# A change to a kernel

A Trainium2 kernel in Tile. Each change is traced through the code before it is run; then its result is given, and at the end why.

## The inputs

From the reference program:

~~~python
D_MODEL = 2048
BATCH = 1
SEQ = 256
DEPTH = 1
CHUNK = 64
N_MIXERS = 2
EPS = 1e-6
GLA_HEADS = 4
GLA_KEY_WIDTH = D_MODEL // 2
GLA_VAL_WIDTH = D_MODEL
GLA_DK = GLA_KEY_WIDTH // GLA_HEADS
GLA_DV = GLA_VAL_WIDTH // GLA_HEADS
GLA_GATE_RANK = 16
GLA_GATE_TEMP = 16.0
GLA_IN_WIDTH = 2 * GLA_KEY_WIDTH + 2 * GLA_VAL_WIDTH + GLA_GATE_RANK
S5_WIDTH = D_MODEL // 2
S5_GROUP = 16
S5_GROUPS = S5_WIDTH // S5_GROUP
S5_STATE = 64
S5_DT_MIN = 1e-3
S5_DT_MAX = 1e-1
S5_EIG_CLIP = -1e-4
MLP_HIDDEN = 4 * D_MODEL
kernel_name = "hybrid_gla_s5_stream_block"
~~~

The reference program's inputs, by name, type and shape:

~~~text
x: float32 [1, 256, 2048]
gla_norm: float32 [1, 2048]
gla_w_in: float32 [1, 2048, 6160]
gla_w_gate_up: float32 [1, 16, 1024]
gla_b_gate: float32 [1, 1024]
gla_o_norm: float32 [1, 512]
gla_w_out: float32 [1, 2048, 2048]
s5_norm: float32 [0, 2048]
s5_w_in: float32 [0, 2048, 1024]
s5_lam_re: float32 [0, 64, 64]
s5_lam_im: float32 [0, 64, 64]
s5_log_dt: float32 [0, 64]
s5_b_re: float32 [0, 64, 64, 16]
s5_b_im: float32 [0, 64, 64, 16]
s5_c_re: float32 [0, 64, 16, 64]
s5_c_im: float32 [0, 64, 16, 64]
s5_d: float32 [0, 1024]
s5_w_out: float32 [0, 1024, 4096]
mlp_norm: float32 [1, 2048]
mlp_w_up: float32 [1, 2048, 8192]
mlp_w_down: float32 [1, 8192, 2048]
final_norm: float32 [2048]
~~~

## The kernel

This version passes the check below. Parts that the changes do not touch are left out, as marked.

~~~python
from collections import deque
from contextlib import ExitStack, contextmanager
import concourse.bass as bass
import concourse.tile as tile
from concourse import mybir
from concourse._compat import with_exitstack
from concourse.masks import make_identity
F32 = mybir.dt.float32
F32R = mybir.dt.float32r
AF = mybir.ActivationFunctionType
ALU = mybir.AluOpType
P = 128
T = 256
NT = T // P
D = 2048
KT = D // P
HEADS = 4
DK = 256
DV = 512
KEYW = HEADS * DK
RANK = 16
CHUNK = 64
GATE_TEMP = 16.0
HID = 8192
EPS = 1e-6
G = 1024
GT = 512
WMAX = G + RANK
SLOT = 1088
WRAP = 16
ROW = 320
CUT = 12
OFF = 48
EVEN = (5, 6)
MR = 2 * GT
ROUNDS = HID // MR
WARM = 8
FINE = 3
@with_exitstack
def tile_gla_mlp(ctx, tc, x, xt, cols, w_vg, w_in, w_gate, w_out, w_up, w_down, final_norm, out):
    nc = tc.nc
    const = ctx.enter_context(tc.tile_pool(name="const", bufs=1))
    big = ctx.enter_context(tc.tile_pool(name="big", bufs=2))
    mid = ctx.enter_context(tc.tile_pool(name="mid", bufs=1))
    wpool = ctx.enter_context(tc.tile_pool(name="wpool", bufs=5))
    tmp = ctx.enter_context(tc.tile_pool(name="tmp", bufs=2))
    st = ctx.enter_context(tc.tile_pool(name="st", bufs=3))
    psum = ctx.enter_context(tc.tile_pool(name="psum", bufs=1, space=bass.MemoryType.PSUM))
    acc_free, aux_free = deque(range(6)), deque([6, 7])
    def psum_bank(i, name="acc"):
        return psum.tile([P, 512], F32, tag=f"b{i}", name=name)
    def acc_banks(n):
        acc_free.rotate(-n)
        return [psum_bank(acc_free[k - n]) for k in range(n)]
    def aux_bank():
        aux_free.rotate(-1)
        return psum_bank(aux_free[-1], "aux")
    side = deque()
    def pump(n=1):
        with tc.issue_after(last_hi[0].ins), tc.issue_after(last_lo[0].ins):
            for _ in range(n):
                if side:
                    side.popleft()()
    def flush():
        while side:
            side.popleft()()
    last_mm, newest, ordered = [None], [None], [False]
    last_load, last_hi, last_lo, last_sum, last_end = [None], [None], [None], [None], [None]
    def copy_hi(to, raw):
        with ExitStack() as order:
            if last_end[0]:
                order.enter_context(tc.issue_after(last_end[0]))
            if ordered[0]:
                order.enter_context(tc.issue_after(last_hi[0].ins))
            last_hi[0] = nc.scalar.copy(to, raw)
    def slots():
        return [wpool.tile([P, SLOT], F32R, tag=i, name=i) for i in ("hi", "lo")]
    def parts(raw, n, to, pieces=None):
        hi, lo = to
        for s in (slice(*p) for p in pieces or [(0, n)]):
            copy_hi(hi[:, s], raw[:, s])
            with ExitStack() as order:
                if last_sum[0]:
                    order.enter_context(tc.issue_after(last_sum[0]))
                last_lo[0] = nc.vector.tensor_tensor(lo[:, s], raw[:, s], hi[:, s].bitcast(F32), op=ALU.subtract)
        return hi, lo
    n_raw = [None]
    def raw_tile():
        if n_raw[0] is not None:
            n_raw[0] += 1
            if n_raw[0] % 7 == 0:
                return wpool.tile([P, G], F32, tag="more", name="raw", bufs=1)
        return wpool.tile([P, WMAX], F32, tag="raw", name="raw", bufs=6)
    def weights(src, n, pieces=None, room=None, gap=None):
        to = room or slots()
        raw = raw_tile()
        loads, pieces = pieces or ([(0, n)], [(0, n)])
        for s in (slice(*p) for p in loads):
            dst = raw[:, s]
            if len(src.shape) == 3:
                dst = dst.rearrange("p (i c) -> p i c", i=2)
                with ExitStack() as order:
                    if n_raw[0] == 7:
                        order.enter_context(tc.issue_after(last_load[0].ins))
                    last_load[0] = nc.sync.dma_start(out=dst, in_=src)
                between = SLOT - OFF - 2 * GT if gap else 0
                to = [a[:, OFF - between : OFF + 2 * GT + between].rearrange("p (i c) -> p i c", i=2)[:, :, between:] for a in to]
                copy_hi(to[0], dst)
                with ExitStack() as order:
                    if last_sum[0]:
                        order.enter_context(tc.issue_after(last_sum[0]))
                    last_lo[0] = nc.vector.tensor_tensor(to[1], dst, to[0].bitcast(F32), op=ALU.subtract)
                return to
            else:
                last_load[0] = (nc.sync if last_load[0] else nc.scalar).dma_start(out=dst, in_=src[:, s])
        return parts(raw, n, to, pieces)
    def halves(o, x, w, first, last):
        n = w.shape[-1]
        for c in range(0, n, T) if n % T == 0 else (0,):
            m = slice(c, c + T) if n % T == 0 else slice(0, n)
            nc.tensor.matmul(o[:, m], x, w[:, m], start=first and c == 0, stop=last, skip_group_check=True)
    def natural(row, source, n, cuts, pumps=1, ahead=None, order=range(KT)):
        acc = acc_banks(NT * len(cuts))
        acc = [acc[t * len(cuts) : (t + 1) * len(cuts)] for t in range(NT)]
        for step, kt in enumerate(order):
            wh, wl = weights(source(kt), n, ahead and ahead(kt))
            terms = lambda t: [(row(kt, t)[x], (wh, wl)[y]) for x, y in ((0, 0), (0, 1), (1, 0))]
            if ahead and step == 0:
                for c, (lo, hi) in enumerate(cuts):
                    for i in (0, 2, 1):
                        for t in range(NT):
                            s, w = terms(t)[i]
                            halves(acc[t][c], s, w[:, lo:hi], i == 0, False)
            else:
                odd = [c for c, (lo, hi) in enumerate(cuts) if (hi - lo) % T]
                for group in ([c for c in range(len(cuts)) if c not in odd], odd):
                    for t in range(NT):
                        for i, (s, w) in enumerate(terms(t)):
                            for c in group:
                                lo, hi = cuts[c]
                                halves(acc[t][c], s, w[:, lo:hi], step == 0 and i == 0, step == KT - 1 and i == 2)
            if step < KT - 1:
                pump(pumps)
        return acc
    def pair_of(w, kp, c0, even):
        return weights(w[2 * kp * P : 2 * (kp + 1) * P, c0 : c0 + GT].rearrange("(i p) c -> p i c", p=P), 2 * GT, gap=kp in even)
    def turned(row, w, c0, even=(0,), acc=None):
        acc = acc or acc_banks(GT // P // 2)
        for kp in range(KT // 2):
            wh, wl = pair_of(w, kp, c0, even)
            for i in range(2):
                kt = 2 * kp + i
                ah, al = row(kt)
                for j in range(GT // P):
                    s = slice(j * P, (j + 1) * P)
                    o = acc[j // 2][:, j % 2 * T : (j % 2 + 1) * T]
                    for n, (u, m) in enumerate(((wh, ah), (wh, al), (wl, ah))):
                        nc.tensor.matmul(
                            o, u[:, i, s], m, start=kt == 0 and n == 0 and j % 2 == 0,
                            stop=kt == KT - 1 and n == 2, skip_group_check=True,
                        )
                if kt < KT - 1:
                    pump()
        return acc
    HALF = [(0, 512), (512, 1024)]
    def even_at(a, b):
        order = [kt for kt in range(KT) if kt not in EVEN]
        order.insert(a, EVEN[0])
        order.insert(b, EVEN[1])
        return order
    def rows(w, c0, n=G, r0=0):
        return lambda kt: w[r0 + kt * P : r0 + (kt + 1) * P, c0 : c0 + n]
    colt = const.tile([P, 44], F32, name="colt")
    nc.scalar.dma_start(out=colt, in_=cols)
    g1 = lambda kt: colt[:, kt : kt + 1]
    g2 = lambda kt: colt[:, KT + kt : KT + kt + 1]
    go = lambda i: colt[:, 2 * KT + i : 2 * KT + i + 1]
    bg = lambda i: colt[:, 2 * KT + 4 + i : 2 * KT + 5 + i]
    ones = const.tile([P, P], F32, name="ones")
    nc.vector.memset(ones, 1.0)
    warm = aux_bank()
    for _ in range(WARM):
        nc.tensor.matmul(warm[:, :P], ones, ones, start=True, stop=True)
    one = const.tile([P, 1], F32, name="one")
    nc.scalar.copy(one, ones[:, :1])
    ident = const.tile([P, P], F32, name="ident")
    make_identity(nc, ident)
    mhalf = const.tile([P, 33], F32, name="mhalf")[:, :1]
    nc.gpsimd.memset(mhalf, -0.5)
    zz = big.tile([P, 2, 8, T], F32, tag="C", name="zz")
    kab = big.tile([P, 2, 8, T], F32, tag="C", name="kab")
    xs = [
        [
            big.tile([P, n * ROW + 64], F32R, tag=k + i, name="x" + k, bufs=1)[:, OFF : OFF + n * ROW].rearrange("p (k t) -> p k t", t=ROW)
            for i in "hl"
        ]
        for k, n in (("A", CUT), ("E", KT - CUT))
    ]
    def x_row(kt, lo, hi):
        return [a[:, kt - CUT * (kt >= CUT), lo:hi] for a in xs[kt >= CUT]]
    stream_x = lambda kt: x_row(kt, WRAP, WRAP + T)
    xe_gt = mid.tile([P, 4 * T], F32R, tag="ee", name="xe_gt")
    xe = xe_gt[:, : 2 * T].rearrange("p (i k s) -> p i k s", i=2, k=2)
    def plain_x(kt, t):
        return x_row(kt, t * P, (t + 1) * P)
    def row_x(kt, t):
        if kt in EVEN and t == 0:
            return [xe[:, i, EVEN.index(kt)] for i in range(2)]
        return plain_x(kt, t)
    def wrap_input(part, lo, hi):
        h, l = (a[:, lo:hi] for a in xs[part])
        nc.scalar.copy(h[:, :, T : T + WRAP], h[:, :, :WRAP].bitcast(F32))
        nc.vector.tensor_copy(l[:, :, T : T + WRAP], l[:, :, :WRAP].bitcast(F32))
    def from_bank(dst, bank):
        b = bank.rearrange("p (i t) -> p i t", i=2)
        nc.scalar.copy(dst[:, :, WRAP:T], b[:, :, : T - WRAP])
        nc.vector.tensor_copy(dst[:, :, :WRAP], b[:, :, T - WRAP :])
    xv = xt.rearrange("p (kt t) -> p kt t", t=T)
# ... lines 219 to 237 left out
    def split_input(kt):
        if kt == KT - 1:
            wrap_input(0, 0, CUT)
        h, l = x_row(kt, 0, T)
        nc.scalar.activation(h, xr[:, kt, :], AF.Copy, scale=g1(kt))
        nc.vector.scalar_tensor_tensor(l, xr[:, kt, :], g1(kt), h.bitcast(F32), op0=ALU.mult, op1=ALU.subtract)
        if kt in EVEN:
            i = EVEN.index(kt)
            nc.scalar.copy(xe[:, 0, i], h[:, :P].bitcast(F32))
            nc.vector.tensor_copy(xe[:, 1, i], l[:, :P].bitcast(F32))
    h = const.tile([P, NT, D], F32, name="h")
    GR = 64 + RANK
    wgu = mid.tile([GR, KEYW], F32, tag="db", name="wgu")
    wgs = mid.tile([GR, KEYW + 64], F32R, tag="qt", name="wgs")[:, OFF : OFF + KEYW]
    r1 = const.tile([P, NT], F32, name="r1")
    r1k = const.tile([P, NT], F32, name="r1k")
    def clear_gate():
        nc.gpsimd.memset(wgu, 0.0)
        nc.gpsimd.memset(gn, 0.0)
    def load_h(t, half):
        c = slice(half * G, (half + 1) * G)
        with tc.issue_after(last_load[0].ins):
            nc.sync.dma_start(out=h[:, t, c], in_=x[t * P : (t + 1) * P, c])
    def load_gate():
        for p in (0, 32, 64):
            with tc.issue_after(last_load[0].ins):
                nc.sync.dma_start(out=wgu[p : p + RANK, :], in_=w_gate)
    ms1 = st.tile([P, NT], F32, name="ms1")
    def rsqrt(dst, ms):
        nc.gpsimd.tensor_tensor(dst, ms, mhalf, op=ALU.pow)
    def token_ssq(t):
        nc.scalar.activation(
            kab[:, 0].rearrange("p b c -> p (b c)"), h[:, t, :], AF.Square,
            accum_out=ms1[:, t : t + 1],
        )
    def token_rsqrt():
        nc.vector.tensor_scalar(ms1, ms1, 1.0 / D, EPS, op0=ALU.mult, op1=ALU.add)
        for t in range(NT):
            rsqrt(r1[:, t : t + 1], ms1[:, t : t + 1])
        nc.vector.tensor_scalar(r1k, r1, DK ** -0.5, None, op0=ALU.mult)
    def split_gate():
        nc.scalar.copy(wgs, wgu)
        nc.vector.tensor_tensor(wgs[64:GR, :], wgu[64:GR, :], wgs[64:GR, :].bitcast(F32), op=ALU.subtract)
# ... lines 281 to 284 left out
    vh = big.tile([P, NT, D], F32R, tag="B", name="vh")
    vl = big.tile([P, NT, D], F32R, tag="B", name="vl")
    gn = tmp.tile([P, NT, GR], F32, tag="t512", name="gn", bufs=1)
    def put_v(bank, n, t, c0):
        nc.scalar.activation(vh[:, t, c0 : c0 + n], bank[:, :n], AF.Copy, scale=r1[:, t : t + 1])
        nc.vector.scalar_tensor_tensor(
            vl[:, t, c0 : c0 + n], bank[:, :n], r1[:, t : t + 1],
            vh[:, t, c0 : c0 + n].bitcast(F32), op0=ALU.mult, op1=ALU.subtract,
        )
# ... lines 294 to 304 left out
    dq = const.tile([P, 8, 2], F32, name="dq")
# ... lines 306 to 309 left out
    def turn_gate():
        b = acc_banks(1)[0]
        for t in range(NT):
            nc.tensor.transpose(b[:GR, t * P : (t + 1) * P], gn[:, t, :], ident)
        nc.scalar.copy(gt, b[:GR, :T])
        m = slice(32, 32 + RANK)
        nc.vector.tensor_tensor(gt[m, :], b[m, :T], gt[m, :].bitcast(F32), op=ALU.subtract)
    def gate_logits(i):
        b = acc_banks(1)[0]
        for j in range(2):
            c = 2 * i + j
            nc.tensor.matmul(b[:, j * T : (j + 1) * T], wgs[:, c * P : (c + 1) * P], gt, start=True, stop=True)
        for j in range(2):
            c = 2 * i + j
            o = slice(c * T, (c + 1) * T)
            s = b[:, j * T : (j + 1) * T]
            nc.scalar.activation(z0[:, o], s, AF.Abs, bias=bg(c))
            nc.vector.tensor_scalar(z1[:, o], s, bg(c), 0.0, op0=ALU.add, op1=ALU.min)
    def part(i):
        return slice(i * KEYW, (i + 1) * KEYW), slice(4 * i, 4 * i + 4)
    def gate_exp():
        nc.scalar.activation(z0, z0, AF.Exp, scale=-1.0)
    def gate_ln():
        nc.scalar.activation(z0, z0, AF.Ln, bias=1.0)
    def gate_log(i):
        o, _ = part(i)
        nc.vector.tensor_tensor(z1[:, o], z1[:, o], z0[:, o], op=ALU.subtract)
    def gate_scan(c):
        for lo, hi, before in ((0, P, 0.0), (T - CHUNK, T, 0.0), (P, T - CHUNK, zz[:, 0, c, T - 1 :])):
            nc.vector.tensor_tensor_scan(
                zz[:, 0, c, lo:hi], ones[:, : hi - lo], zz[:, 1, c, lo:hi], before, op0=ALU.mult, op1=ALU.add
            )
    def gate_spans(i):
        _, c = part(i)
        end = z0c[:, c, 1:3, CHUNK - 1 :].to_broadcast([P, 4, 2, P])
        nc.vector.tensor_tensor(z1v[:, c], end, z0v[:, c], op=ALU.subtract)
    def gate_spans_even():
        nonlocal db
        db = mid.tile([P, 8, 2, CHUNK], F32, tag="db", name="db")
        end = z0c[:, :, 0::3, CHUNK - 1 :].to_broadcast([P, 8, 2, CHUNK])
        nc.vector.tensor_tensor(db, end, z0c[:, :, 0::3, :], op=ALU.subtract)
    def gate_decays():
        nc.scalar.activation(z1, z1, AF.Exp, scale=1.0 / GATE_TEMP)
    def gate_decays_even():
        nc.scalar.activation(db, db, AF.Exp, scale=1.0 / GATE_TEMP)
        nc.scalar.activation(dq, z0v[:, :, 1, CHUNK - 1 :: CHUNK], AF.Exp, scale=1.0 / GATE_TEMP)
# ... lines 356 to 364 left out
    def decay_k(c):
        kc = kab[:, 0, c].rearrange("p (b s) -> p b s", b=4)
        kb = kab[:, 1, c, :P].rearrange("p (b s) -> p b s", b=2)
        nc.vector.tensor_tensor(kb, kc[:, 0::3], db[:, c], op=ALU.mult)
        nc.vector.tensor_tensor(kab[:, 0, c], kab[:, 0, c], zz[:, 1, c], op=ALU.mult)
    for half in range(2):
        acc = turned(stream_x, w_in, KEYW + half * GT, even=(0,) if half else (2, 3), acc=None if half else [aux_bank(), aux_bank()])
        for b in range(2):
            c0 = 4 * half + 2 * b
            from_bank(kab[:, 0, c0 : c0 + 2], acc[b])
    side.extend([lambda c=c: decay_k(c) for c in range(8)])
    QW = T + 3 * CHUNK
    qt = mid.tile([P, 8, QW], F32, tag="qt", name="qt")
    def extend_q(c):
        nc.scalar.copy(qt[:, c, T : T + CHUNK], qt[:, c, CHUNK:P])
        nc.vector.tensor_tensor(
            qt[:, c, T + CHUNK :].rearrange("p (b s) -> p b s", b=2),
            qt[:, c, P:T].rearrange("p (b s) -> p b s", b=2),
            dq[:, c, :].unsqueeze(2).to_broadcast([P, 2, CHUNK]),
            op=ALU.mult,
        )
    for half in range(2):
        acc = turned(stream_x, w_in, half * GT, even=())
        for b in range(2):
            c0 = 4 * half + 2 * b
            from_bank(qt[:, c0 : c0 + 2], acc[b])
        side.extend([lambda c=c: extend_q(c) for c in range(4 * half, 4 * half + 4)])
    at = big.tile([P, 2, HEADS, 3 * P + 64], F32R, tag="C", name="at")
    ath, atl = ([at[:, i, hd, OFF : OFF + 3 * P] for hd in range(HEADS)] for i in range(2))
    def scores(hd, banks=None):
        ba, bb = banks or (aux_bank(), aux_bank())
        c0 = 2 * hd
        def mm(o, k, q):
            for c in range(2):
                nc.tensor.matmul(o, kab[:, k[0], c0 + c, k[1] : k[1] + P], q(qt[:, c0 + c]), start=c == 0, stop=c == 1)
        mm(bb[:, P:T], (1, 0), lambda q: q[:, :T].rearrange("p (b s) -> p b s", b=4)[:, 0::3])
        mm(ba[:, CHUNK:T], (0, 0), lambda q: q[:, T:])
        mm(bb[:, :P], (0, P), lambda q: q[:, P:T])
        a_h, a_l = ath[hd], atl[hd]
        first, last = slice(0, CHUNK), slice(CHUNK, P)
        for t, parts, b, src, dst, n in (
            (0, slice(0, P), ba, CHUNK, CHUNK, 3 * CHUNK),
            (0, first, bb, P, 0, CHUNK),
            (1, slice(0, P), bb, 0, T, CHUNK),
            (1, last, bb, T - CHUNK, T + CHUNK, CHUNK),
        ):
            o = slice(dst, dst + n)
            nc.scalar.activation(a_h[parts, o], b[parts, src : src + n], AF.Copy, scale=r1[parts, t : t + 1])
            nc.vector.scalar_tensor_tensor(
                a_l[parts, o], b[parts, src : src + n], r1[parts, t : t + 1], a_h[parts, o].bitcast(F32),
                op0=ALU.mult, op1=ALU.subtract,
            )
        for a in (a_h, a_l):
            nc.gpsimd.memset(a[last, :CHUNK].bitcast(F32), 0.0)
            nc.gpsimd.memset(a[first, T + CHUNK :].bitcast(F32), 0.0)
    def two_scores(hd):
        spare = [psum_bank(i, "aux") for i in list(acc_free)[:2]]
        scores(hd)
        scores(hd + 1, spare)
    side.extend([nothing] * 4 + [lambda: two_scores(0), nothing, lambda: two_scores(2)])
    acc = natural(row_x, rows(w_in, 3 * KEYW), G, HALF, order=even_at(9, 11))
    flush()
    for t in range(NT):
        for c in range(2):
            put_v(acc[t][c], 512, t, G + 512 * c)
    on = big.tile([P, NT, D], F32, tag="C", name="on")
    def attend(hd, t):
        o = aux_bank()
        blocks = [(0, 0)] if t == 0 else [(0, P), (1, T)]
        vs = slice(hd * DV, (hd + 1) * DV)
        n = 0
        for src, lo in blocks:
            a_h, a_l = (a[hd][:, lo : lo + P] for a in (ath, atl))
            for s, v in ((a_h, vh), (a_h, vl), (a_l, vh)):
                halves(o, s, v[:, src, vs], n == 0, n == 3 * len(blocks) - 1)
                n += 1
        ss = st.tile([P, 1], F32, tag="oss", name="oss")
        sq = tmp.tile([P, DV], F32, tag="t512", name="sq", bufs=1)
        nc.scalar.activation(sq, o, AF.Square, scale=r1k[:, t : t + 1], accum_out=ss)
        nc.vector.tensor_scalar(ss, ss, 1.0 / DV, EPS, op0=ALU.mult, op1=ALU.add)
        rs = st.tile([P, 1], F32, tag="ors", name="ors")
        rsqrt(rs, ss)
        nc.vector.tensor_scalar(on[:, t, vs], o, r1k[:, t : t + 1], rs, op0=ALU.mult, op1=ALU.mult)
    side.extend([lambda: None] + [lambda hd=hd, t=t: attend(hd, t) for hd in range(HEADS) for t in range(NT)])
    oth = otl = None
    some = mid.tile([P, 7, 512], F32, tag="qt", name="some")
    def gate_out(acc, c0):
        for c in range(2):
            for t in range(NT):
                lo = c0 + 512 * c
                s = some[:, 2 * c + t]
                nc.scalar.activation(s, acc[t][c], AF.Silu, scale=r1[:, t : t + 1])
                nc.vector.tensor_tensor(on[:, t, lo : lo + 512], on[:, t, lo : lo + 512], s, op=ALU.mult)
    S3, S2, S1, S4, A12, A11, A22, A21 = range(8)
    def form_sums(f, tt):
        tt(f[:, S3], f[:, A21], f[:, A11], ALU.subtract)
        tt(f[:, S2 : S1 + 1], f[:, A22 : A22 + 1].to_broadcast([P, 2, P]), f[:, 0::7], ALU.add)
        tt(f[:, S4], f[:, A12], f[:, S2], ALU.subtract)
    def weight_sums(u):
        nc.vector.tensor_tensor(u[:, 2], u[:, 0], u[:, 2], op=ALU.subtract)
        return nc.vector.tensor_tensor(u[:, 1::2], u[:, 1::2], u[:, 2:3].to_broadcast([P, 2, T]), op=ALU.subtract)
    FORMED = (0, 1, 7)
    in_forms = lambda a: a.rearrange("p (f s) -> p f s", f=8)
    raw_forms = [in_forms(some[:, 4:6].rearrange("p a b -> p (a b)")), in_forms(mid.tile([P, G], F32, tag="db", name="form"))]
    def turn_pair(kp, bank, gain, to):
        raw_form = raw_forms[kp == 1]
        for i in range(2):
            s = bank[:, i * T : (i + 1) * T].rearrange("p (t s) -> p t s", t=NT)
            nc.scalar.activation(raw_form[:, A12 + 1 - i :: 2], s, AF.Copy, scale=gain(2 * kp + i))
        form_sums(raw_form, lambda o, x, y, op: nc.vector.tensor_tensor(o, x, y, op=op))
        nc.scalar.copy(to[0], raw_form)
        nc.vector.tensor_tensor(to[1], raw_form, to[0].bitcast(F32), op=ALU.subtract)
    def turn(src, row, gain, q, forms_of=None, banks=None):
        bs = banks or [aux_bank(), aux_bank()]
        for i in range(4):
            kt, b, o = 4 * q + i, bs[i // 2], i % 2 * T
            for t in range(NT):
                newest[0] = nc.tensor.matmul(
                    b[:, o + t * P : o + (t + 1) * P], src[:, t, kt * P : (kt + 1) * P], ident, is_transpose=True,
                    start=i % 2 == t == 0, stop=i % 2 == t == 1, skip_group_check=True,
                ).ins
        for kp in (2 * q, 2 * q + 1):
            if forms_of and kp in FORMED:
                turn_pair(kp, bs[kp - 2 * q], gain, forms_of(kp))
                continue
            for kt in (2 * kp, 2 * kp + 1):
# ... lines 491 to 494 left out
                nc.scalar.activation(dh, s, AF.Copy, scale=gain(kt))
                nc.vector.scalar_tensor_tensor(dl, s, gain(kt), dh.bitcast(F32), op0=ALU.mult, op1=ALU.subtract)
    once_x = lambda kt, t: (plain_x if kt == EVEN[1] else row_x)(kt, t)
    acc = natural(once_x, rows(w_in, 4 * KEYW), G, HALF, order=even_at(0, 6))
    flush()
    gate_out(acc, 0)
    oth, otl = (big.tile([P, KT * T + 192], F32R, tag="B", name="ot" + i) for i in "hl")
    of_pairs = big.tile([P, 4 * G + 64], F32R, tag="C", name="of")[:, OFF:-16].rearrange("p (b i f s) -> p b i f s", b=2, i=2, f=8)
    BOTH = (4, 5)
    def forms_o(kp):
        if kp < 2:
            return [of_pairs[:, kp, i] for i in range(2)]
        return [a[:, OFF : OFF + G].rearrange("p (f s) -> p f s", f=8) for a in (oth, otl)]
    def place_o(kt):
        e = BOTH[0]
        if kt in BOTH:
            return e * T + 64 + (kt - e) * (T + 64), P + OFF
        return kt * T + (OFF if kt < e else OFF + 128), P
    def row_o(kt, t):
        if kt // 2 in FORMED:
            return [a[:, (A11, A21)[t] - kt % 2] for a in forms_o(kt // 2)]
        o, d = place_o(kt)
        return [a[:, o + t * d : o + t * d + P] for a in (oth, otl)]
    def turned_o(kt):
        o, d = place_o(kt)
        return [a[:, o : o + 2 * d].rearrange("p (t s) -> p t s", t=NT)[:, :, :P] for a in (oth, otl)]
    gain_o = lambda kt: go(kt % 4)
    def turns(src, row, gain, q0):
        return [f for q in (q0, q0 + 1) for f in (nothing, lambda q=q: turn(src, row, gain, q))]
    two = lambda a: a.rearrange("p (f s) -> p f s", f=2)
    out_banks = {}
    def begin_out(g):
        for t in range(NT):
            out_banks[g, t] = bank = psum_bank(out_ids[2 * (g % 2) + t])
            nc.scalar.copy(bank, h[:, t, g * GT : (g + 1) * GT])
    def spare_out(g):
        return [psum_bank(out_ids[2 * (1 - g % 2) + t], "aux") for t in range(NT)]
# ... lines 532 to 541 left out
    hs = const.tile([P, NT, 4], F32, name="hs")
    GROUPS = D // GT
    comb = some[:, 0:3].rearrange("p a b -> p (a b)").rearrange("p (f s) -> p f s", f=6)
    @contextmanager
    def then_mm():
        with ExitStack() as order:
            if last_mm[0]:
                order.enter_context(tc.issue_after(last_mm[0]))
            yield
        last_mm[0] = newest[0]
    def out_group(g, order, summed, between):
        tt = nc.vector.tensor_tensor
        banks = [out_banks[g, t] for t in range(NT)]
        sums_banks = []
        begun = set()
        pending = None
        block = lambda i, n=1: slice(i * T, (i + n) * T)
        def product(bank, o, a, w, n, last=False):
            for x in a[: 2 - n]:
                for d in range(0, w.shape[-1], T):
                    newest[0] = nc.tensor.matmul(
                        bank[:, o + d : o + d + T], x, w[:, d : d + T],
                        start=bank in sums_banks and bank.name not in begun, stop=last, skip_group_check=True,
                    ).ins
                    begun.add(bank.name)
        def products(these, w, last=False):
            with then_mm():
                for n in range(2):
                    for bank, o, a, c in these:
                        product(bank, o, a, w[n][:, c], n, last and n == 1)
        for step, kp in enumerate(order):
# ... lines 573 to 601 left out
            if by:
                def pending(u=raw, at=at, final=kp == [k for k in order if k in summed][-1]):
                    to = slots()
                    for a in range(2):
# ... lines 606 to 619 left out
        for t in range(NT):
            o = h[:, t, g * GT : (g + 1) * GT].rearrange("p (f s) -> p f s", f=2)
            tt(o, two(banks[t]), comb[:, 4 * t : 4 * t + 2], op=ALU.add)
    def ssq_h(g):
        for t in range(NT):
            sq = tmp.tile([P, GT], F32, tag="t512", name="sq", bufs=1)
            nc.scalar.activation(sq, h[:, t, g * GT : (g + 1) * GT], AF.Square, accum_out=hs[:, t, g : g + 1])
    ORDER = (3, 0, 2, 1, 4, 7, 5, 6)
    newest[0] = None
# ... lines 629 to 633 left out
    hth, htl = (big.tile([P, KT, T], F32R, tag="A" + i, name="h" + i, bufs=1) for i in "hl")
    turned_h = lambda kt: [a[:, kt, :].rearrange("p (t s) -> p t s", t=NT) for a in (hth, htl)]
    for g in range(1, GROUPS):
        out_group(g, ORDER, FORMED, {
            1: lambda: turn(h, turned_h, g2, g - 1), 4: lambda: ssq_h(g - 1),
            **({3: lambda: begin_out(g + 1)} if g + 1 < GROUPS else {}),
        })
    sums = [big.tile([P, 4, T], F32, tag="E" + i, name="sums", bufs=1) for i in "hl"]
    sums += [mid.tile([P, 4, T], F32, tag=i, name="sums") for i in ("db", "ee")]
    r2 = const.tile([P, NT], F32, name="r2")
    def scale2():
        ssq_h(GROUPS - 1)
        ms2 = st.tile([P, NT], F32, name="ms2")
        nc.vector.reduce_sum(ms2, hs, axis=mybir.AxisListType.X)
        nc.vector.tensor_scalar(ms2, ms2, 1.0 / D, EPS, op0=ALU.mult, op1=ALU.add)
        for t in range(NT):
            rsqrt(r2[:, t : t + 1], ms2[:, t : t + 1])
    def scale2_diagonals():
        for t in range(NT):
            nc.vector.tensor_scalar(free_work[:, t * P : (t + 1) * P], ident, r2[:, t : t + 1], None, op0=ALU.mult)
    def last_turn():
        b = psum_bank(others[-1], "row")
        with then_mm():
            for t in range(NT):
                c = slice(t * P, (t + 1) * P)
                newest[0] = nc.tensor.matmul(b[:, c], ones, free_work[:, c], start=True, stop=True).ins
        with then_mm():
            turn(h, turned_h, g2, 3)
        nc.scalar.copy(r2row, b[:, :T])
    side.extend([nothing] * 3 + [scale2, nothing, scale2_diagonals] + [nothing] * 2 + [last_turn])
    KP = MR // P // 2
    work = mid.tile([P, 2 * G + T], F32, tag="qt", name="work")
    form, free_work, r2row = (work[:, slice(*c)] for c in ((0, G), (G, 2 * G), (2 * G, 2 * G + T)))
    acts = [[None] * (KP // 2) for _ in range(ROUNDS)]
    def order_of(m):
        return range(GROUPS)[:: 1 if m % 2 else -1]
    def by_sums(m, g, kp):
        if m == ROUNDS - 1:
            return (g, kp) in ((0, 2), (0, 3), (1, 2))
        return m < ROUNDS - 2 or g != order_of(m)[-1] or kp == 1
    LEAD = KT + 2
    UPS = ROUNDS * MR // GT * KT // 2
    firsts, others = list(acc_free)[:2], list(acc_free)[2:]
    free = deque([*firsts, *aux_free, *others])
    def matmul(o, x, w, first, last):
        newest[0] = nc.tensor.matmul(o, x, w, start=first, stop=last, skip_group_check=True).ins
    def up():
        ended = deque()
        n_steps = [0]
        def piece():
            if ended:
                with tc.issue_after(last_lo[0].ins), tc.issue_after(last_hi[0].ins):
                    ended.popleft()()
                if n_steps[0] == UPS:
                    last_end[0], last_sum[0] = (i or j for i, j in zip(newest_form, (last_end[0], last_sum[0])))
        for m in range(ROUNDS):
            for q in range(MR // GT):
                taken = [free.popleft() for _ in range(2)]
                acc = [psum_bank(i, "up") for i in taken]
                even = ((4,), (0,))[q] if m == 0 else (6,) if (m, q) in ((ROUNDS // 2 - 1, 0), (ROUNDS - 1, 1)) else ()
                for kp in range(KT // 2):
                    yield from up_step(acc, m * MR + q * GT, kp, even)
                    n_steps[0] += 1
                    piece()
                    yield
                if m == 0:
                    flush()
                ended.extend(ends(m, q, acc, taken))
        while ended:
            yield
            piece()
            yield
    def up_step(acc, c0, kp, even):
        w = pair_of(w_up, kp, c0, even)
        def products(i, n):
            for j in range(GT // P):
                k = 1 - j % 2
                o = acc[j // 2][:, k * T : (k + 1) * T]
                for a in ((hth, htl), (hth,))[n]:
                    matmul(
                        o, w[n][:, i, j * P : (j + 1) * P], a[:, 2 * kp + i],
                        kp == i == n == 0 and a is hth and j % 2 == 0, kp == KT // 2 - 1 and n == 1,
                    )
        for i in range(2):
            with then_mm():
                products(i, 0)
            if 2 * kp + i < KT - 1:
                pump()
# ... lines 722 to 726 left out
    def on_act(i):
        newest_form[0] = i.ins
    def on_vector(i):
        newest_form[1] = i.ins
    def ends(m, q, acc, taken):
        act = big.tile([P, 4 * G + 64], F32R, tag="BC"[q], name="act")[:, OFF:-16]
        acts[m][q] = act = act.rearrange("p (b i f s) -> p b i f s", b=2, i=2, f=8)
        normal = []
        def start():
            normal.extend(normalized(acc[b], free_work[:, b * 2 * T : (b + 1) * 2 * T]) for b in range(2))
            free.extend(taken)
# ... lines 738 to 744 left out
    def normalized(bank, s):
        s = s.rearrange("p (i t) -> p i t", i=2)
        on_vector(nc.vector.scalar_tensor_tensor(
            s, bank.rearrange("p (i t) -> p i t", i=2), 0.0, r2row.unsqueeze(1).to_broadcast([P, 2, T]),
            op0=ALU.max, op1=ALU.mult,
        ))
        return s
    form = form.rearrange("p (f s) -> p f s", f=8)
    ways_of = lambda m, kp: {by_sums(m, g, kp) for g in range(GROUPS)}
    def forms(m, kp, s):
        f = form
        on_act(nc.scalar.activation(
            f[:, A12:].rearrange("p (t i) s -> p i t s", t=2), s.rearrange("p i (t s) -> p i t s", t=2), AF.Square
        ))
        if True in ways_of(m, kp):
            form_sums(f, lambda o, x, y, op: on_vector(nc.vector.tensor_tensor(o, x, y, op=op)))
    def form_parts(m, kp, act):
        ways = ways_of(m, kp)
        some = slice(0 if True in ways else A12, 8 if False in ways else A21)
        x = form[:, some].rearrange("p f s -> p (f s)")
        oh, ol = (act[:, i, some].rearrange("p f s -> p (f s)") for i in range(2))
        on_act(nc.scalar.copy(oh, x))
        on_vector(nc.vector.tensor_tensor(ol, x, oh.bitcast(F32), op=ALU.subtract))
    def stationary(m, kp, f):
        return [acts[m][kp // 2][:, kp % 2, i, f] for i in range(2)]
    left, right = slice(0, T), slice(T, 2 * T)
    used, begun = set(), set()
    late = {}
    def copy_end(to, src):
        with tc.issue_after(last_hi[0].ins), ExitStack() as order:
            if last_end[0]:
                order.enter_context(tc.issue_after(last_end[0]))
            last_end[0] = nc.scalar.copy(to, src).ins
    def going_on(bank, src):
        copy_end(bank, src)
        used.add(bank.name)
        return bank
    P16, B32, P57, BX4 = range(4)
    def home(k, g):
        if k in (P16, P57):
            return sums[g][:, 1:3] if k == P16 else sums[g][:, 0::3]
        return h[:, k // 2, g * GT : (g + 1) * GT].rearrange("p (f s) -> p f s", f=2)
    def begin(k, g):
        i = free.popleft()
        bank = psum_bank(i)
        if k in (B32, BX4) or g in begun:
            copy_end(two(bank), home(k, g))
            used.add(bank.name)
        return i, bank
    cuts = [HALF, [(0, 512), (512, 768), (768, 1024)]]
    acc = [[], []]
    def last_banks(t, cs=slice(0, 2)):
        for lo, hi in cuts[t][cs]:
            acc[t].append(going_on(psum_bank(free.popleft())[:, : hi - lo], h[:, t, G + lo : G + hi]))
    def settle(*ks):
        for k in ks:
            late.pop(k, lambda: None)()
    def down(passes):
        ahead = pending = None
        quick = False
        units = 0
        for n, (m, g) in enumerate(passes):
            fresh = not n or passes[n - 1][1] != g
            if fresh:
                banks = ahead or ({} if n else {k: begin(k, g) for k in (B32, P16)})
                ahead = None
                if m == ROUNDS - 1:
                    flush()
            ends = n + 1 == len(passes) or passes[n + 1][1] != g
            first = min(kp for kp in range(KP) if by_sums(m, g, kp)) if fresh else None
            if fresh:
                quick = first == 0
            for kp in range(KP):
                last = ends and kp == KP - 1
                alone = units + LEAD >= UPS
                by_parts = by_sums(m, g, kp)
                def products(n, these, w, banks=banks, last=last):
                    with then_mm():
                        for k, o, a, c in these:
                            bank = banks[k][1]
                            for x in a[: 2 - n]:
                                for d in range(0, c.stop - c.start, T):
                                    matmul(
                                        bank[:, o + d : o + d + T], x, w[n][:, c.start + d : c.start + d + T],
                                        bank.name not in used, last and n == 1,
                                    )
                                    used.add(bank.name)
                raw = raw_tile()[:, : 2 * GT]
                c0 = m * MR + 2 * kp * P
                src = w_down[c0 : c0 + 2 * P, g * GT : (g + 1) * GT].rearrange("(i p) c -> p i c", p=P)
                if by_parts:
                    for i in range(2):
                        last_load[0] = nc.sync.dma_start(out=raw[:, i * GT : (i + 1) * GT], in_=src[:, i])
                    nc.gpsimd.dma_start(out=raw[:, :T], in_=src[:, 0, T:], accum_op=ALU.add)
                else:
                    last_load[0] = nc.sync.dma_start(out=raw.rearrange("p (i c) -> p i c", i=2), in_=src)
                w = parts(raw, 2 * GT, slots(), [(T * by_parts, 2 * GT)])
                if fresh and quick and kp < 2:
                    pass
                elif fresh and kp == 0:
                    banks.update({k: begin(k, g) for k in (B32, BX4)})
                elif fresh and kp == first:
                    settle(P16)
                    banks[P16] = begin(P16, g)
                elif fresh and kp > first and P57 not in banks:
                    settle(P57)
                    banks[P57] = begin(P57, g)
                at = lambda f, m=m, kp=kp: stationary(m, kp, f)
                block = lambda i, n=1: slice(i * T, (i + n) * T)
                if by_parts:
                    these = (P16, 0, at(A11), block(1)), (B32, T, at(A12), block(3)), (B32, 0, at(S4), block(2))
                    u = raw.rearrange("p (f s) -> p f s", f=4)
                    with tc.issue_after(last_lo[0].ins):
                        last_sum[0] = weight_sums(u).ins
                else:
                    these = [
                        (k, 0, at(f[i]), block(2 * i, 2))
                        for i in range(2) for k, f in ((B32, (A11, A12)), (BX4, (A21, A22)))
                    ]
                for part in range(2):
                    products(part, these, w)
                if pending:
                    for _ in pending:
                        pass
                    pending = None
                yield
                if fresh and kp == first and not quick and not alone:
                    settle(P57)
                    banks[P57] = begin(P57, g)
                ahead_of = passes[n + 1] if last and n + 1 < len(passes) else None
                def of_sums(u=raw, products=products, at=at, kp=kp, banks=banks, quick=fresh and quick, g=g, then=ahead_of):
                    nonlocal ahead
                    to = slots()
                    if quick and kp < 2:
                        settle((B32, P16)[kp])
                        if kp == 0:
                            banks[P57] = begin(P57, g)
                    if then and by_sums(*then, 0):
                        ahead = {k: begin(k, then[1]) for k in (B32, P16)}
                    for a in range(2):
                        copy_hi(*(x.rearrange("p (f s) -> p f s", f=4)[:, a::2] for x in (to[0][:, :G], u)))
                    if quick and kp == 0:
                        settle(P57)
                        banks[BX4] = begin(BX4, g)
                    elif quick and kp == 1:
                        settle(BX4)
                    with tc.issue_after(last_lo[0].ins):
                        last_lo[0] = nc.vector.tensor_tensor(to[1][:, :G], u, to[0][:, :G].bitcast(F32), op=ALU.subtract)
                    early = (P57, 0, at(S1), block(0)), (P16, T, at(S2), block(2))
                    late = (P57, T, at(S3), block(1)), (BX4, T, at(A22), block(3))
                    products(0, early, to)
                    yield
                    products(0, late, to)
                    products(1, (*early, *late), to)
                if by_parts:
                    if alone:
                        pending = of_sums()
                    else:
                        rest = of_sums()
                        next(rest)
                yield
                if by_parts and not alone:
                    next(rest, None)
                units += 1
                if last:
                    if n + 1 < len(passes):
                        m1, g1 = passes[n + 1]
                        assert by_sums(m1, g1, 0) == bool(ahead)
                    else:
                        last_banks(0)
                if fresh and kp == first + alone and not quick:
                    settle(B32, BX4)
            if ends:
                def end(k, i, bank, g=g):
                    copy_end(home(k, g), two(bank))
                    free.append(i)
                late.update({k: lambda k=k, end=end, of=banks[k]: end(k, *of) for k in range(4)})
                begun.add(g)
                if m == ROUNDS - 1 or m == ROUNDS - 2 and g > 1:
                    late[BX4] = lambda f=late[BX4], g=g: (f(), side.extend(combine(g)))
    def combine(g):
        e = sums[g]
        tt = lambda o, x, y, op: lambda: nc.vector.tensor_tensor(e[:, o], e[:, x], e[:, y], op=op)
        def put(t):
            hv = h[:, t, g * GT : (g + 1) * GT].rearrange("p (i s) -> p i s", i=2)
            nc.vector.tensor_tensor(hv, hv, e[:, :2], op=ALU.add)
        return [
            tt(2, 1, 2, ALU.add), tt(0, 0, 2, ALU.subtract), lambda: put(0),
            tt(1, 2, 3, ALU.add), tt(0, 0, 3, ALU.subtract), lambda: put(1),
        ]
    passes = [(m, g) for m in range(ROUNDS) for g in order_of(m) if m < ROUNDS - 1 or g < 2]
    n_raw[0] = 0
    steps = up()
    for _ in range(2 * LEAD):
        next(steps)
    for _ in down(passes):
        next(steps, None)
    fb = mid.tile([P, D], F32, tag="qt", name="fb")
    nc.scalar.dma_start(out=fb, in_=final_norm.unsqueeze(0).to_broadcast([P, D]))
    hf = big.tile([P, NT, D], F32, tag="Ah", name="hf", bufs=1)
    fs = const.tile([P, NT, 6], F32, name="fs")
    n_fs = [0] * NT
    def square(t, src):
        n = src.shape[-1]
        sq = tmp.tile([P, 512], F32, tag="t512", name="sqf", bufs=1)
        nc.scalar.activation(sq[:, :n], src, AF.Square, accum_out=fs[:, t, n_fs[t] : n_fs[t] + 1])
        n_fs[t] += 1
    def times_gain(t, src, lo):
        n = src.shape[-1]
        nc.vector.tensor_tensor(hf[:, t, lo : lo + n], src, fb[:, lo : lo + n], op=ALU.mult)
    def finish(t, lo, n):
        src = h[:, t, lo : lo + n]
        square(t, src)
        times_gain(t, src, lo)
    KL = MR // P
    LAST, ROOM = 6, 2
    room = big.tile([P, 2, ROOM, G], F32R, tag="Al", name="room", bufs=1)
    def last_step(kt, w, t, c):
        lo, hi = cuts[t][c]
        a = stationary(ROUNDS - 1, kt // 2, (A11, A21)[t] - kt % 2)
        for i, (x, y) in enumerate(((0, 0), (0, 1), (1, 0))):
            halves(acc[t][c], a[x], w[y][:, lo:hi], False, kt == KL - 1 and i == 2)
    side.extend([lambda t=t: finish(t, 0, 512) for t in range(NT)])
# ... lines 968 to 990 left out
    for t in range(NT):
        for c, (lo, hi) in enumerate(cuts[t]):
# ... lines 993 to 999 left out
            some = st.tile([P, 1], F32, tag="some", name="some")
# ... lines 1001 to 1003 left out
            sf = st.tile([P, 1], F32, tag="sf", name="sf")
# ... lines 1005 to 1007 left out
        rf = st.tile([P, 1], F32, tag="rf", name="rf")
# ... lines 1009 to 1016 left out
def kernel(**inputs):
# ... lines 1018 to 1022 left out
    def of(name):
        return _np.asarray(inputs[name])
# ... lines 1025 to 1042 left out
    for name, a in given.items():
        a = _np.ascontiguousarray(a)
        arrays[f"in_{name}"] = a
        args.append(nc.dram_tensor(f"in_{name}", a.shape, _mybir.dt.from_np(a.dtype), kind="ExternalInput").ap())
    args.append(nc.dram_tensor("out_0", (T, D), _mybir.dt.float32, kind="ExternalOutput").ap())
# ... lines 1048 to 1052 left out
~~~

## The check

Each version is built for the chip and then run in the instruction-level simulator with its race detector on. The run must end, and the outputs must be finite and agree with the reference within bounds. A version can fail by a data race, a semaphore race, a deadlock, NaN or inf, wrong values, a read of memory that it has not written, or a refusal by the build. The simulator fills memory that was never written with NaN and refuses most reads of bytes that still belong to an earlier tile. Tile gives a tile its slot at its first write; tiles of one tag take their slots in the order in which the code first writes them, while other ready work may be reordered; a deadlock over slots is found when the kernel is built.

## Change 1, to the kernel above

~~~diff
--- before.py
+++ after.py
@@ -34,7 +34,7 @@
 EVEN = (5, 6)
 MR = 2 * GT
 ROUNDS = HID // MR
-WARM = 8
+WARM = 7
 FINE = 3
 @with_exitstack
 def tile_gla_mlp(ctx, tc, x, xt, cols, w_vg, w_in, w_gate, w_out, w_up, w_down, final_norm, out):
@@ -46,6 +46,7 @@
     tmp = ctx.enter_context(tc.tile_pool(name="tmp", bufs=2))
     st = ctx.enter_context(tc.tile_pool(name="st", bufs=3))
     psum = ctx.enter_context(tc.tile_pool(name="psum", bufs=1, space=bass.MemoryType.PSUM))
+    dram = ctx.enter_context(tc.tile_pool(name="dram", bufs=1, space=bass.MemoryType.DRAM))
     acc_free, aux_free = deque(range(6)), deque([6, 7])
     def psum_bank(i, name="acc"):
         return psum.tile([P, 512], F32, tag=f"b{i}", name=name)
@@ -55,12 +56,14 @@
     def aux_bank():
         aux_free.rotate(-1)
         return psum_bank(aux_free[-1], "aux")
-    side = deque()
+    side, jobs = deque(), deque()
     def pump(n=1):
         with tc.issue_after(last_hi[0].ins), tc.issue_after(last_lo[0].ins):
             for _ in range(n):
                 if side:
                     side.popleft()()
+            if jobs:
+                jobs.popleft()()
     def flush():
         while side:
             side.popleft()()
@@ -162,6 +165,40 @@
                 if kt < KT - 1:
                     pump()
         return acc
+    def weight_sums(u):
+        nc.vector.tensor_tensor(u[:, 2], u[:, 0], u[:, 2], op=ALU.subtract)
+        return nc.vector.tensor_tensor(u[:, 1::2], u[:, 1::2], u[:, 2:3].to_broadcast([P, 2, T]), op=ALU.subtract)
+    MADE_OUT = ()
+    MADE_DOWN = ((0, 1), (1, 1), (1, 2), (1, 3))
+    made = {}
+    def make_sums(key, src):
+        made[key] = dram.tile([2, P, G], F32R, tag=f"made{len(made)}", name="made")
+        raw, to = [], []
+        def load():
+            raw.append(wpool.tile([P, G], F32, tag="more", name="raw", bufs=1))
+            for i in range(2):
+                nc.gpsimd.dma_start(out=raw[0][:, i * GT : (i + 1) * GT], in_=src[:, i])
+        def high():
+            u = raw[0].rearrange("p (f s) -> p f s", f=4)
+            nc.vector.tensor_tensor(u[:, 0], u[:, 0], u[:, 1], op=ALU.add)
+            weight_sums(u)
+            to.extend(slots())
+            nc.scalar.copy(to[0][:, :G], raw[0])
+            nc.gpsimd.dma_start(out=made[key][0], in_=to[0][:, :G])
+        def low():
+            nc.vector.tensor_tensor(to[1][:, :G], raw[0], to[0][:, :G].bitcast(F32), op=ALU.subtract)
+            nc.gpsimd.dma_start(out=made[key][1], in_=to[1][:, :G])
+        return load, high, low
+    def make_all():
+        pair = lambda w, c0, g: w[c0 : c0 + 2 * P, g * GT : (g + 1) * GT].rearrange("(i p) c -> p i c", p=P)
+        todo = [make_sums((None, g, kp), pair(w_out, 2 * kp * P, g)) for g, kp in MADE_OUT]
+        todo += [make_sums((ROUNDS - 1, g, kp), pair(w_down, (ROUNDS - 1) * MR + 2 * kp * P, g)) for g, kp in MADE_DOWN]
+        for load, high, low in todo:
+            if jobs:
+                jobs[-1] = lambda then=load, first=jobs[-1]: (first(), then())
+            else:
+                jobs.append(load)
+            jobs.extend([lambda: None, high, low])
     HALF = [(0, 512), (512, 1024)]
     def even_at(a, b):
         order = [kt for kt in range(KT) if kt not in EVEN]
@@ -422,6 +459,7 @@
         scores(hd)
         scores(hd + 1, spare)
     side.extend([nothing] * 4 + [lambda: two_scores(0), nothing, lambda: two_scores(2)])
+    make_all()
     acc = natural(row_x, rows(w_in, 3 * KEYW), G, HALF, order=even_at(9, 11))
     flush()
     for t in range(NT):
@@ -460,9 +498,6 @@
         tt(f[:, S3], f[:, A21], f[:, A11], ALU.subtract)
         tt(f[:, S2 : S1 + 1], f[:, A22 : A22 + 1].to_broadcast([P, 2, P]), f[:, 0::7], ALU.add)
         tt(f[:, S4], f[:, A12], f[:, S2], ALU.subtract)
-    def weight_sums(u):
-        nc.vector.tensor_tensor(u[:, 2], u[:, 0], u[:, 2], op=ALU.subtract)
-        return nc.vector.tensor_tensor(u[:, 1::2], u[:, 1::2], u[:, 2:3].to_broadcast([P, 2, T]), op=ALU.subtract)
     FORMED = (0, 1, 7)
     in_forms = lambda a: a.rearrange("p (f s) -> p f s", f=8)
     raw_forms = [in_forms(some[:, 4:6].rearrange("p a b -> p (a b)")), in_forms(mid.tile([P, G], F32, tag="db", name="form"))]
@@ -669,7 +704,7 @@
         return range(GROUPS)[:: 1 if m % 2 else -1]
     def by_sums(m, g, kp):
         if m == ROUNDS - 1:
-            return (g, kp) in ((0, 2), (0, 3), (1, 2))
+            return (g, kp) in ((0, 1), (0, 2), (0, 3), (1, 1), (1, 2), (1, 3))
         return m < ROUNDS - 2 or g != order_of(m)[-1] or kp == 1
     LEAD = KT + 2
     UPS = ROUNDS * MR // GT * KT // 2
@@ -802,6 +837,7 @@
     def down(passes):
         ahead = pending = None
         quick = False
+        rooms = []
         units = 0
         for n, (m, g) in enumerate(passes):
             fresh = not n or passes[n - 1][1] != g
@@ -818,6 +854,7 @@
                 last = ends and kp == KP - 1
                 alone = units + LEAD >= UPS
                 by_parts = by_sums(m, g, kp)
+                ready = made.get((m, g, kp))
                 def products(n, these, w, banks=banks, last=last):
                     with then_mm():
                         for k, o, a, c in these:
@@ -832,7 +869,17 @@
                 raw = raw_tile()[:, : 2 * GT]
                 c0 = m * MR + 2 * kp * P
                 src = w_down[c0 : c0 + 2 * P, g * GT : (g + 1) * GT].rearrange("(i p) c -> p i c", p=P)
-                if by_parts:
+                if ready is not None:
+                    last_load[0] = nc.sync.dma_start(out=raw[:, T:GT], in_=src[:, 0, T:])
+                    last_load[0] = nc.sync.dma_start(out=raw[:, GT:], in_=src[:, 1])
+                    if not rooms:
+                        for i in "hl":
+                            rooms.extend(big.tile([P, 2, 2, G], F32R, tag="A" + i, name="pre", bufs=1).rearrange("p b i c -> b p i c"))
+                    ready_in = rooms.pop(0)
+                    for i in range(2):
+                        last_load[0] = nc.sync.dma_start(out=ready_in[:, i], in_=ready[i])
+                    ready = [ready_in[:, i] for i in range(2)]
+                elif by_parts:
                     for i in range(2):
                         last_load[0] = nc.sync.dma_start(out=raw[:, i * GT : (i + 1) * GT], in_=src[:, i])
                     nc.gpsimd.dma_start(out=raw[:, :T], in_=src[:, 0, T:], accum_op=ALU.add)
@@ -854,8 +901,9 @@
                 if by_parts:
                     these = (P16, 0, at(A11), block(1)), (B32, T, at(A12), block(3)), (B32, 0, at(S4), block(2))
                     u = raw.rearrange("p (f s) -> p f s", f=4)
-                    with tc.issue_after(last_lo[0].ins):
-                        last_sum[0] = weight_sums(u).ins
+                    if not ready:
+                        with tc.issue_after(last_lo[0].ins):
+                            last_sum[0] = weight_sums(u).ins
                 else:
                     these = [
                         (k, 0, at(f[i]), block(2 * i, 2))
@@ -872,24 +920,26 @@
                     settle(P57)
                     banks[P57] = begin(P57, g)
                 ahead_of = passes[n + 1] if last and n + 1 < len(passes) else None
-                def of_sums(u=raw, products=products, at=at, kp=kp, banks=banks, quick=fresh and quick, g=g, then=ahead_of):
+                def of_sums(u=raw, products=products, at=at, kp=kp, banks=banks, quick=fresh and quick, g=g, then=ahead_of, to=ready):
                     nonlocal ahead
-                    to = slots()
+                    copied = not to
+                    to = to or slots()
                     if quick and kp < 2:
                         settle((B32, P16)[kp])
                         if kp == 0:
                             banks[P57] = begin(P57, g)
                     if then and by_sums(*then, 0):
                         ahead = {k: begin(k, then[1]) for k in (B32, P16)}
-                    for a in range(2):
+                    for a in range(2 * copied):
                         copy_hi(*(x.rearrange("p (f s) -> p f s", f=4)[:, a::2] for x in (to[0][:, :G], u)))
                     if quick and kp == 0:
                         settle(P57)
                         banks[BX4] = begin(BX4, g)
                     elif quick and kp == 1:
                         settle(BX4)
-                    with tc.issue_after(last_lo[0].ins):
-                        last_lo[0] = nc.vector.tensor_tensor(to[1][:, :G], u, to[0][:, :G].bitcast(F32), op=ALU.subtract)
+                    if copied:
+                        with tc.issue_after(last_lo[0].ins):
+                            last_lo[0] = nc.vector.tensor_tensor(to[1][:, :G], u, to[0][:, :G].bitcast(F32), op=ALU.subtract)
                     early = (P57, 0, at(S1), block(0)), (P16, T, at(S2), block(2))
                     late = (P57, T, at(S3), block(1)), (BX4, T, at(A22), block(3))
                     products(0, early, to)
~~~

### Trace

1. The diff, hunk by hunk.
 - `WARM` goes from 8 to 7, so one fewer warm-up matmul goes into the `warm` bank.
 - A DRAM pool `dram` is added, with one tag per made tile.
 - `jobs` joins `side`, and each `pump` runs one job after the side entries.
 - `weight_sums` moves up unchanged. `make_sums` and `make_all` are new: they use tags `more`, `hi` and `lo`, and write four DRAM tiles `[2, P, G]` of F32R.
 - `make_all()` is called before the natural pass over `3 * KEYW`.
 - `by_sums` in the last round now covers kp 1, 2, 3 for both g 0 and g 1.
 - `down` gains `rooms` (tags `Ah`, `Al`) and a `ready` path with loads on `nc.sync`.
 - `of_sums` takes `to=ready` and skips the copies and the subtraction when it is set.

2. The warm-up. The seven matmuls each carry `start=True, stop=True` into a bank whose result no printed line reads. Nothing depends on the count, so this closes.

3. Job count. The first `make_sums` gives load, nothing, high, low. Each later load is folded into the previous `low`. The total is 1 + 4*3 = 13 jobs. `natural` pumps when `step < KT - 1`, which is 15 times, so all 13 run inside the first natural pass after `make_all()`. The DRAM tiles are therefore written in code order long before `down`. `MADE_OUT = ()` adds none.

4. Could the job tiles deadlock on slots? `more` has one buffer. Its `raw` is last read in `low`, and the next load comes after that inside the same job, so the release precedes the next first write. Outside `down`, `n_raw[0]` is None, so `raw_tile` does not take `more`. The `hi` and `lo` slots have five buffers. `high` writes `to[0]` and `low` writes `to[1]` one pump later, with only one `weights` call between. That call reads nothing from the job's tiles, so no cycle appears.

5. Are the job's values the same sums? The old path loads both rows, then adds `src[:, 0, T:]` into `raw[:, :T]` by an accumulating DMA. The new one does `u[:, 0] + u[:, 1]`, which is the same sum, followed by the same `weight_sums`. On the ready path, `raw[:, T:GT]` and `raw[:, GT:]` are loaded, and `parts` reads only `(T * by_parts, 2 * GT)`, that is 256 to 1024. The unwritten first 256 columns of `raw` are not read by `parts`, and `weight_sums` is skipped by `if not ready`. In `of_sums`, `u` is read only in the copies and the subtraction, both off. No unwritten read follows.

6. Rooms against `hth` and `htl`. Each `pre` tile is 2*2*1024 = 4096 words, the same as `[P, KT, T]` = 16*256. The last reads of `hth`/`htl` are the up matmuls. UPS = 8*1024/512*16/2 = 128 and LEAD = 18, so up's products end around unit 110. The first ready unit is (7, 0, 1), unit 28*4+1 = 113, so the old tiles have had all their code-order reads. Two tiles give four rooms, and MADE_DOWN has four keys. `rooms.extend(...)` iterates over an access pattern with b leading; no printed line shows whether that iteration is supported, so it stays open and carries no weight.

7. Is each new DMA operand legal for its queue? The stores are `nc.gpsimd.dma_start(out=made[key][0], in_=to[0][:, :G])`, F32R to F32R on the GpSimd queue. The loads back are `last_load[0] = nc.sync.dma_start(out=ready_in[:, i], in_=ready[i])`. `ready_in` is a slice of `big.tile([P, 2, 2, G], F32R, ...)`, and `ready` is the DRAM tile declared `F32R`. The Trainium skill's page "DMA: Bandwidth & Descriptors" says that a float32r source is read as float32, so a float32r destination always counts as a cast. A cast during DMA belongs to the GpSimd queue only, and this is enforced at build time. The equal names on both sides do not help: the source becomes float32 and the destination stays float32r.

8. Does anything bitcast the destination to F32? The rearrange on `pre` is `"p b i c -> b p i c"`, with no bitcast, and `ready_in[:, i]` is passed as it stands. The printed older HWDGE loads go into F32 tiles: `raw` is `F32` in `raw_tile`, and so are `h`, `wgu` and `colt`. The F32R tiles are filled by engine copies. So this load is a new kind of operand for `nc.sync`, and it is refused when traced. The GpSimd stores are on the queue where a cast is allowed.

9. Bank bookkeeping in the last round. For (7, 0), `first` is 1 instead of 2 and `quick` is False. At kp 0, B32 and BX4 begin; at kp 1, P16; at kp 2, P57 through `kp > first`. `alone` is true because 112 + 18 >= 128. The pending sums of kp 1 run inside kp 2, after P57 exists. `settle(B32, BX4)` happens at kp 2. The bank order closes.

10. Where do pending sums end? With `alone`, a `by_parts` step only sets `pending = of_sums()`, and the next step runs `for _ in pending`. (7, 0, 3) is drained at (7, 1, 0). For (7, 1), the old set held only kp 2, drained at kp 3. The new set includes (1, 3), the last step of the last pass (unit 119). After it comes `last_banks(0)`, then the `ends` block, and `down` returns. No printed line of `down` drains `pending` after the loop, and `pending` is local, so the left-out lines outside cannot reach it.

11. Effect of step 10. The products with S1, S2, S3 and A22 for that 256-row slice of `w_down` never enter P57, P16 and BX4 of g 1, while the A11, A12 and S4 products do. The combined result for columns 512 to 1023 would be finite and wrong. This needs a version that builds, so it ranks behind step 8.

12. Weighing. Two faults stand. The HWDGE load of F32R into F32R is met first, while the kernel is traced, and does not depend on a schedule. The dropped last `of_sums` would appear only in the values afterwards. If the builder accepts the F32R load as a plain copy, wrong values follow instead. The forecast is a build refusal at `nc.sync.dma_start(out=ready_in[:, i], in_=ready[i])`.

Verdict before the run: the build refuses it (chance of passing: 5 in 100).

### Result

The version was refused by the build.

~~~text
ValueError: only gpsimd can initiate dmas that cast (dtypes that differ, or float32r to float32r), but attempted to cast in_=AP(tensor=Tile(name='made_1776', shape=VecI64([2, 128, 1024]), dtype=dt.float32r, base_partition=0, manual_sbuf_range=None, manual_base_name=None, donated_from=None), offset=0, ap=[[1024, 128], [1, 1024]], const_val=None, runtime_checks=(), dep_tracking_offset=None) to out=AP(tensor=Tile(name='pre_13229', shape=VecI64([128, 2, 2, 1024]), dtype=dt.float32r, base_partition=0, manual_sbuf_range=None, manual_base_name=None, donated_from=None), offset=0, ap=[[4096, 128], [1, 1024]], const_val=None, runtime_checks=(), dep_tracking_offset=None)
  line 1099, in kernel: tile_gla_mlp(tc, *args)
  line 990, in tile_gla_mlp: for _ in down(passes):
  line 880, in down: last_load[0] = nc.sync.dma_start(out=ready_in[:, i], in_=ready[i])
~~~

## Trying a fix

Steps 7 and 8 found it: line 880 in `down` loads `made_1776` into `pre_13229`, both `float32r`, through `nc.sync`; the message allows only gpsimd. The queue must change, as for the stores. Step 10's undrained `pending` is mended too.

~~~diff
--- before.py
+++ after.py
@@ -878,5 +878,5 @@
                     ready_in = rooms.pop(0)
                     for i in range(2):
-                        last_load[0] = nc.sync.dma_start(out=ready_in[:, i], in_=ready[i])
+                        nc.gpsimd.dma_start(out=ready_in[:, i], in_=ready[i])
                     ready = [ready_in[:, i] for i in range(2)]
                 elif by_parts:
@@ -973,4 +973,6 @@
                 if m == ROUNDS - 1 or m == ROUNDS - 2 and g > 1:
                     late[BX4] = lambda f=late[BX4], g=g: (f(), side.extend(combine(g)))
+        for _ in pending or ():
+            pass
     def combine(g):
         e = sums[g]
~~~

The F32R loads join the F32R stores on the queue that may cast, and `last_load` stays on the preceding sync load. The drain emits the S1, S2, S3 and A22 products of (7, 1, 3) before `down` returns, so the deferred bank copies see them. Scheduling was never reached: a slot deadlock among `more`, `hi` and `lo`, or one in the left-out tail, remains possible. Passing is more likely than not. Chance of passing: 72 in 100.

The patched version passed the check.

The run confirms that the build accepts the F32R loads on `nc.gpsimd` and that the whole version passes in the simulator; it was not run on a chip. The patch cures the refusal. It gives up issuing these loads from `nc.sync`. So the try's "The queue must change" is too strict: by the same rule, viewing both operands through `.bitcast(F32)` and staying on `nc.sync` was another possible mend. The drain of `pending` was not tested alone, so its need rests on the code. No printed line after `down` runs the last deferred bank copies; that they see the drained products is read from the printed `late` entries and rests on left-out lines.

## Why change 1 failed

The deciding rule comes from the message and from the Trainium skill's page "DMA: Bandwidth & Descriptors": a float32r source is read as float32, so a float32r destination always casts, and a cast belongs to GpSimd. Before the change, the printed `nc.sync` loads landed in F32 tiles such as `raw`, and the printed writes to F32R tiles were engine instructions, so no printed load fell under the rule.

On a chip. The build refuses this version, so no program exists and nothing reaches a chip.

The trace in hindsight. The forecast before the first run was right. Steps 7 and 8 decided it.

Step 9 is false in "For (7, 0), `first` is 1 instead of 2": (7, 0) follows (6, 0), so `fresh` is False, `first` is None and no bank begins there. The sequence described belongs to (7, 1), which is fresh with `first` 1, from unit 116.

Step 4 is false in "Outside `down`, `n_raw[0]` is None": `n_raw[0] = 0` stands before `steps = up()`, so the loads of `up` also count, and every seventh raw tile takes `more`. The jobs run long before that line, so the step's conclusion does not change.

Step 6 left iteration over the rearranged tile open; the traceback reached the load with a `pre` operand, so it works.

Steps 10 and 11 hold by the code: nothing drained the sums of (7, 1, 3). The failing version stopped before any values existed, and the patched version drains them after the loop, so no run shows that fault by itself.

To carry over. When a change adds a spill to DRAM or its reload with a float32r destination, check that it is issued from GpSimd or made a plain F32 copy by viewing the operands as F32, because a float32r destination counts as a cast even from a float32r source, and only GpSimd may start a cast.
